# A change to a kernel

A Trainium2 kernel in raw Bass. Each change is traced through the code before it is run; then its result is given, and at the end why.

## The inputs

From the reference program:

~~~python
D_MODEL = 1024
BATCH = 1
SEQ = 512
DEPTH = 1
CHUNK = 64
Q_BLOCK = 128
MLA_HEADS = 8
MLA_NOPE = 64
MLA_ROPE = 32
MLA_QK = MLA_NOPE + MLA_ROPE
MLA_V = 64
Q_LORA = 256
KV_LORA = 128
ROPE_BASE = 10000.0
CA_HEADS = 8
CA_HEAD_DIM = 64
LEFT_CHUNKS = 8
BAND = (LEFT_CHUNKS + 1) * CHUNK
MAX_REL = 256
MLA_WIDTH = MLA_HEADS * MLA_V
CA_WIDTH = CA_HEADS * CA_HEAD_DIM
IN_WIDTHS = (Q_LORA, KV_LORA, MLA_ROPE, CA_WIDTH, CA_WIDTH, CA_WIDTH, D_MODEL, D_MODEL)
IN_WIDTH = Q_LORA + KV_LORA + MLA_ROPE + 3 * CA_WIDTH + 2 * D_MODEL
N_GROUPS = 4
EXPERTS_PER_GROUP = 8
N_EXPERTS = N_GROUPS * EXPERTS_PER_GROUP
TOP_K = 2
EXPERT_FF = 256
NORM_EPS = 1e-6
NEG_INF = -1e30
N_MOD = 6
D_MIX = 2 * D_MODEL
D_ATT = D_MIX // 2
ATT_HEAD_DIM = 64
ATT_HEADS = D_ATT // ATT_HEAD_DIM
ATT_STEPS = 128
DILATIONS = (1, 4, 16)
D_SSM = D_MIX - D_ATT
SSM_HEAD_DIM = 64
SSM_HEADS = D_SSM // SSM_HEAD_DIM
SSM_GROUPS = 2
SSM_STATE = 128
CONV_WIDTH = 4
CHUNK_2 = 128
NORM_EPS_2 = 1e-5
def setup_inputs(seed=0):
    out = dict(first_inputs(seed))
    for name, value in second_inputs(seed + 1).items():
        if name != "x":
            out[name + "_2"] = value
    return out
def setup_inputs(seed=0):
    import zlib
    import numpy as np
    out = dict(_drawn_inputs(seed))
    spreads = {}
    factors = {'g_mix': 3.245,
     'g_q': 8.0,
     'g_kv': 3.425,
     'b_re': 11.138,
     'conv_b_2': 3.549,
     'ln_b_2': 2.675,
     'b_rg': 5.2,
     'g_ffn': 2.872}
    for name, (base, spread) in spreads.items():
        noise = np.random.default_rng([zlib.crc32(name.encode()), seed]).standard_normal(out[name].shape)
        drawn = base * np.exp(spread * noise) if base else spread * noise
        out[name] = __import__('jax').numpy.asarray(drawn.astype(out[name].dtype))
    for name, factor in factors.items():
        out[name] = (out[name] * factor).astype(out[name].dtype)
    return out
~~~

## The kernel

This version passes the check below. Parts that the changes do not touch are left out, as marked.

~~~python
from contextlib import ExitStack
import numpy as np
import concourse.bass as bass
from concourse import mybir
F32 = mybir.dt.float32
F32R = mybir.dt.float32r
I32 = mybir.dt.int32
ALU = mybir.AluOpType
ACT = mybir.ActivationFunctionType
AX_X = mybir.AxisListType.X
P = 128
T = 512
TT = T // P
D = 1024
KT = D // P
# ... lines 16 to 39 left out
V_NAMES = [("c", 8), ("b_ada", 48), ("g_mix", 8), ("g_ffn", 8), ("g_final", 8), ("g_q", 2), ("g_kv", 1),
           ("conv_w", 48), ("conv_b", 12), ("att_g", 8), ("ssm_g", 8), ("ln_g", 8), ("ln_b", 8),
# ... lines 42 to 50 left out
C2 = float(np.float32(np.float32((TWO_PI - C1) * 2 ** 22).astype(np.int64) // 4096 * 4096) / 2 ** 22)
C3 = float(TWO_PI - C1 - C2)
ROUND = 12582912.0
def build(nc, xT_d, vec_d, rows_d, pos_d, rel_d, wr_d, wdt_d, pre_d, moe_d, post_d, out_d):
    ctx = ExitStack()
    with ctx:
# ... lines 57 to 64 left out
        ring, ring_r = region("ring", [P, PAIR_TILES, D])
        RA = sb("RA", [P, KT, T])
        RB, RBr = region("RB", [P, KT, T])
        RC, RCr = region("RC", [P, KT, T])
        RD, RDr = region("RD", [P, KT, T])
# ... lines 70 to 74 left out
        PQ = sb("PQ", [P, 4, T])
        PB, SQ = PQ[:, 0:2, :], PQ[:, 2:4, :]
        PTB = sb("PTB", [P, 2, T])
        OTK = sb("OTK", [P, 2, T])
        RINV = sb("RINV", [P, T])
        MASK = sb("MASK", [P, T])
        ident = sb("ident", [P, P])
        ones = sb("ones", [P, P])
# ... lines 83 to 85 left out
        small = sb("small", [P, 256])
        w_r = sb("w_r", [P, KT, 64])
        wdt = w_r[:, :, 36:52]
# ... lines 89 to 92 left out
        ps = [ctx.enter_context(nc.psum_tensor(f"ps{i}", [P, T], F32)) for i in range(8)]
        ext_d = nc.dram_tensor("ext_scratch", [HG, 640], F32, kind="Internal").ap()
        exp_d = nc.dram_tensor("expert_rows", [ZERO_ROW + P, D], F32, kind="Internal").ap()
        mod = small[:, 8:56]
        A1 = small[:, 56:64]
        A2 = small[:, 64:72]
        gt1h = small[:, 72:80]
        rowsum = small[:, 80:96]
        rsinv = small[:, 96:112]
        eps1 = small[:, 112:113]
        eps2 = small[:, 113:114]
        cnt = small[:, 114:118]
        rcol = small[:, 114:118]
        aneg = small[:, 120:136]
        tok_w = small[:, 144:152].rearrange("p (j t) -> p j t", j=2)
        tok_row = small[:, 152:160].bitcast(I32)
        slot_w = small[:, 160:162]
        strip_sum = small[:, 180:196]
        half_sum = small[:, 196:232]
        rinv_c = small[:, 232:236]
        late_w = small[:, 164:180].rearrange("p (t e) -> p t e", t=TT)
        ada_rows = [RF[:, 4, :], RF[:, 5, :], RC[:, 4, :]]
        def ada_cols(g, at):
            n = len(ADA_GROUPS[g])
            return at[:, 0:4 * n].rearrange("p (b j) -> p j b", j=n)
        def ada_mods(g, at):
            return at.rearrange("p (j b) -> p j b", b=4)
        def nmax(n, s):
            i = 140 + n % 2 * 2 + s
            return small[:, i:i + 1]
        def sums(n, s):
            i = n // 4 % 2 * 8 + T_ORDER[n % 4] * 2 + s
            return rowsum[:, i:i + 1]
        def pair_sums(tile, pair):
            return tile[:, pair % 2 * 8:pair % 2 * 8 + 8]
        def probs(n):
# ... lines 129 to 134 stand in the diff
        cosT, sinT = PB[:, 0, :], PB[:, 1, :]
        qlT, kvT, krT = RH[:, 0:2, :], RH[:, 2, :], RH[:, 3, :]
        qnT, kvnT = RH[:, 4:6, :], RH[:, 6, :]
        qbT, kbT = RC[:, 0:4, :], RC[:, 4:8, :]
        vb, va = RF[:, 0:4, :], RF[:, 4:8, :]
        oaT, obT = RH[:, 0:4, :], RH[:, 4:8, :]
        RBf = RB[:, :, :].rearrange("p a b -> p (a b)")
        RCf = RC[:, :, :].rearrange("p a b -> p (a b)")
        w_r_in = RCf[:, 0:288].rearrange("p (k n) -> p k n", k=KT)
        wdt_in = RCf[:, 288:416].rearrange("p (k n) -> p k n", k=KT)
        REf = RE[:, :, :].rearrange("p a b -> p (a b)")
        RFf = RF[:, :, :].rearrange("p a b -> p (a b)")
        RDf = RD[:, :, :].rearrange("p a b -> p (a b)")
        RHf = RH[:, :, :].rearrange("p a b -> p (a b)")
        RGf = RG[:, :, :].rearrange("p a b -> p (a b)")
        h2_hi, h2_lo = (r.rearrange("p (t a) c -> p t (a c)", t=TT) for r in (RCr, RGr))
        h2_raw = RGf.rearrange("p (t d) -> p t d", t=TT)
        posm = RBf[:, 0:(MAXPASS * N_EXP + 1) * TT]
        sg = RBf[:, 1040:1552].rearrange("p (a x) -> p a x", a=2)
        hid = MASK[:, :].rearrange("p (a f) -> p a f", a=2)
        hidT = RINV[:, :].rearrange("p (a f s) -> p a f s", a=2, f=2)
        pos0 = RBf[:, 1552:1552 + N_EXP * TT].rearrange("p (t e) -> p t e", t=TT)
# ... lines 157 to 170 left out
        d_col = small[:, 240:248]
# ... lines 172 to 179 left out
        cs_rows = w_r[:, :, :].rearrange("p k n -> p (k n)")[:, 0:P]
# ... lines 181 to 230 left out
        acc = sem("acc")
# ... lines 232 to 281 left out
        mixp = sem("mixp")
# ... lines 283 to 298 left out
        s_out = sem("ssm_out")
        rsum_ok = sem("rsum_ok")
        ln_ok = sem("ln_ok")
        r_ok = sem("r_ok")
        mod_h = sem("mod_h")
        delta_ok = sem("delta_ok")
        cen_ok = sem("cen_ok")
        mu_full = sem("mu_full")
        d_ok = sem("d_ok")
# ... lines 308 to 310 left out
        def V(name, i=0, n=1):
            return vec[:, V_AT[name] + i:V_AT[name] + i + n]
# ... lines 313 to 337 left out
        def used(m):
            if M_V <= m < M_G:
                return acc, PE_V[(m - M_V) // 2] + 2
            if M_V2 <= m < M_XBC:
                return acc, PE_Q2 + 16 + (m - M_V2) // 2 * 2 + 2
            if M_Z <= m < M_OUT:
                return acc, z_tile(m - M_Z) + 1
            for first, e in ((M_XBC, PE_XBC), (M_Q2, PE_Q2), (M_O, PE_O)):
                if first <= m < M_OUT:
                    return acc, e + m - first + 1
            if m >= M_OUT:
                i, last = divmod(m - M_OUT, 2)
                return (acc, PE_OUT + i + 1) if last else (half_used, i + 1)
            return (acc, PE_S1 + m + 1) if m < M_G else (g_used, m - M_G + 1)
# ... lines 352 to 364 left out
        def moe_tile(d, u=None, half=None):
# ... lines 366 to 368 left out
            return both[:, u * D + half * T:u * D + half * T + T]
# ... lines 370 to 411 left out
        def bank(e):
            if PE_XT <= e < PE_BT:
                return ps[e - PE_XT]
            return ps[(e - PE_Q2) % 4] if PE_Q2 <= e < PE_OT2 else ps[6 + e % 2]
# ... lines 416 to 422 left out
        def group_ops(g):
# ... lines 424 to 426 left out
            if g == 1:
                return (lambda h, t: RD[:, h, t * P:(t + 1) * P], lambda h, w: RE[:, h, 0:w],
                        lambda h, j: va[:, j, h * 64:h * 64 + 64], lambda h: MASK[:, :])
            o = (g - 2) * HG
            return (lambda h, t: half(RC, h + o)[:, t * P:(t + 1) * P], lambda h, w: half(RD, h + o)[:, 0:w],
# ... lines 432 to 442 left out
        def _(sp):
# ... lines 444 to 462 left out
            for a in (0, 4):
                sp.dma_start(RA[:, a:a + 4, :],
# ... lines 465 to 494 left out
            sp.wait_ge(acc, PE_O + 6)
            load_pair(4)
            load_pair(5)
            sp.wait_ge(acc, PE_O + KT)
# ... lines 499 to 505 left out
            sp.wait_ge(acc, PE_H + 8)
# ... lines 507 to 512 left out
            with sp.Fori(0, n_over) as q:
                at = sp.value_load(units[0:1, 1, bass.ds(q, 1)], min_val=0, max_val=N_EXP - 1)
                for j in range(PAIR_LOADS):
                    if j % 2 == 0:
                        sp.wait_ge(moe_used, N_CUT + j // 2 + 1 - PASS + q * PASS)
                    sp.dma_start(moe_tile(j // 2)[:, j % 2 * D:j % 2 * D + D],
# ... lines 519 to 533 left out
            for k in range(KT):
                sp.wait_ge(fin_ok, k + 1)
                sp.dma_start(out_d[k * P:(k + 1) * P, :], RC[:, k, :]).then_inc(out_done, 16)
            sp.wait_ge(out_done, 16 * KT)
        @block.tensor
        def _(pe):
# ... lines 540 to 552 left out
            def column(e, w, x, free=None):
                free_bank(e)
                k_n = free or KT
                for k in range(k_n):
                    last = mm(bank(e)[:, :], w[:, k * P:(k + 1) * P], x(k), start=(k == 0), stop=(k == k_n - 1))
                last.then_inc(acc, 1)
# ... lines 559 to 569 left out
            def split_column(e, m, x, ready=None):
                free_bank(e)
                split_tile(bank(e)[:, :], m, x, ready=ready).then_inc(acc, 1)
            def split_two(e, m, x, ready, between=None):
# ... lines 574 to 577 left out
                for k in range(KT):
                    pe.wait_ge(*ready(k))
                    w = slice(k * P, (k + 1) * P)
                    for i in range(2):
                        out = bank(e + i)[:, :]
# ... lines 583 to 585 left out
                        if k == KT - 1:
                            last.then_inc(acc, 1)
# ... lines 588 to 591 left out
            def split_pair_tok(e, m, x):
                xh, xl = x
                pe.wait_ge(w_split, m + 2)
                for t in range(TT):
                    if t % 2 == 0:
                        free_bank(e + t // 2)
                    out = bank(e + t // 2)[:, t % 2 * 256:t % 2 * 256 + 256]
# ... lines 599 to 604 left out
                    if t % 2:
                        last.then_inc(acc, 1)
            def stats(at, n, b, ks=None):
                for k in ks or range(n):
                    pe.wait_ge(sq_ready, at + k + 1)
                    mm(ps[b][:, :], ones[:, :], SQ[:, (at + k) % 2, :], start=(k == 0),
                       stop=(k == n - 1)).then_inc(sq_used, 1)
            def stats_summed(at, n, b):
                pe.wait_ge(sq_used, at + n - 2)
                mm(ps[b][:, :], ones[:, :], SQ[:, 1, :], start=True, stop=False).then_inc(sq_used, 1)
                pe.wait_ge(sq_ready, at + n)
                mm(ps[b][:, :], ones[:, :], SQ[:, 0, :], start=False, stop=True).then_inc(sq_used, 1)
# ... lines 617 to 638 left out
            def attend(groups):
# ... lines 640 to 656 left out
                def turn(n):
                    t = place(n)[2]
                    for s in range(2):
# ... lines 660 to 662 left out
                        for j in range(t + 1):
                            last = nc.tensor.transpose(ps[4 + s][:, j * P:(j + 1) * P],
                                                       probs(n)[:, s, j * P:(j + 1) * P], ident[:, :])
# ... lines 666 to 678 left out
                def spread(pair):
# ... lines 680 to 682 left out
                    for t in range(TT):
                        last = nc.tensor.transpose(ps[7][:, t * P:(t + 1) * P], RINV[:, t * P:(t + 1) * P], ident[:, :])
# ... lines 685 to 687 left out
                if first == 0:
                    pe.wait_ge(mod_ok, 2)
                    pe.wait_ge(w_small, 32)
                    for k in range(KT):
                        last = mm(ps[7][:, 0:36], mod[:, 24 + k:25 + k].to_broadcast([P, P]), w_r[:, k, 0:36],
# ... lines 693 to 725 left out
            def up(e, pairs):
                free_bank(e)
                for n, (w, x) in enumerate(pairs):
                    for i, (a, b) in enumerate(((0, 0), (0, 1), (1, 0))):
                        last = mm(bank(e)[:, :], w[a], x[b], start=(n == i == 0), stop=(n == len(pairs) - 1 and i == 2))
                last.then_inc(acc, 1)
# ... lines 732 to 781 left out
            for k in range(KT):
                pe.wait_ge(h_ok, k + 1)
                s = k % 2
                last = mm(ps[0][64 * s:64 * s + 64, :], w_r[:, k, :], hT(k), start=(k < 2), stop=(k >= KT - 2))
            last.then_inc(lg_raw, 1)
            pe.wait_ge(rinv_ok, 4)
            for t in range(TT):
                last = mm(ps[4][:, 64 + t:65 + t], RINV[:, t * P:(t + 1) * P], ident[:, 0:1], start=True, stop=True)
            last.then_inc(col_full, 1)
            for i in range(KT):
# ... lines 792 to 799 left out
                for c in range(4):
                    last = nc.tensor.transpose(bank(e)[:, c * P:(c + 1) * P], hT(hf * 4 + c)[:, t * P:(t + 1) * P],
                                               ident[:, :])
                last.then_inc(acc, 1)
            pe.wait_ge(mask_ok, 1)
            mm(ps[3][:, 0:P], upper[:, :], chosen[:, :, :].rearrange("p t e -> p (t e)"), start=True, stop=False)
            mm(ps[3][:, N_EXP:P], ones[:, :], earlier[:, :, :].rearrange("p t e -> p (t e)"), start=False,
               stop=True).then_inc(pos_full, 1)
            for t in range(TT):
                last = mm(ps[4][:, 0:N_EXP], ones[:, :], chosen[:, t, :], start=(t == 0), stop=(t == TT - 1))
# ... lines 810 to 867 left out
            def turn_hidden(p, q=0):
                pe.wait_ge(hid_done, p + 1 + q)
                for f in range(2):
                    last = nc.tensor.transpose(ps[2 + p % 2][:, f * P:(f + 1) * P], hid[:, p % 2, f * P:(f + 1) * P],
                                               ident[:, :])
# ... lines 873 to 931 left out
            for u in range(2):
                for t in range(TT):
                    last = nc.tensor.transpose(ps[u][:, t * P:(t + 1) * P], OHr[:, 1, t, u * P:(u + 1) * P].bitcast(F32), ident[:, :])
# ... lines 935 to 941 left out
            def feature_rows(k):
# ... lines 943 to 948 left out
                for t in range(TT):
                    mm(out[:, t * P:(t + 1) * P], top_rows[1][:, t, k * P:(k + 1) * P], ident[:, :], start=(t == 0),
# ... lines 951 to 956 left out
            xT = lambda k: RA[:, k, :]
# ... lines 958 to 962 left out
            for a in range(2):
                mm(ps[4][:, :], ones[:, :], RC[:, a, :], start=(a == 0), stop=(a == 1)).then_inc(sq_used, KT // 2)
            for i in range(2, 8):
                split_column(PE_Q2 + i, M_Q2 + i, x2)
            for t in range(TT):
                last = mm(ps[5][:, t:t + 1], RINV[:, t * P:(t + 1) * P], ident[:, 0:1], start=True, stop=True)
# ... lines 969 to 995 left out
            for i in range(8):
# ... lines 997 to 999 left out
                for c in range(4):
                    last = nc.tensor.transpose(bank(e)[:, c * P:(c + 1) * P],
                                               RG[:, hf * 4 + c, t * P:(t + 1) * P], ident[:, :])
                last.then_inc(acc, 1)
# ... lines 1004 to 1007 left out
            mm(ps[1][:, 64:128], ones[:, :], adt_all, start=True, stop=True)
# ... lines 1009 to 1014 left out
            for g in range(2):
                e = PE_BT + g
                free_bank(e)
                for t in range(TT):
                    last = nc.tensor.transpose(bank(e)[:, t * P:(t + 1) * P], RF[:, g, t * P:(t + 1) * P], ident[:, :])
                last.then_inc(acc, 1)
            def spread_sums(c, qs):
                if 4 * c + qs[1] >= 2:
                    pe.wait_ge(dd_ok, 4 * c + qs[1] - 1)
                for h in range(4):
                    for q in qs:
                        half_rows = slice(64 * (q % 2), 64 * (q % 2) + 64)
                        row = 64 * (q % 2) + 16 * c + 4 * q + h
                        last = mm(ps[2 + q % 2][:, h * P:(h + 1) * P],
                                  ident[half_rows, row:row + 1].to_broadcast([64, P]), cs_rows[half_rows, :],
# ... lines 1030 to 1046 left out
            for c in range(TT):
                if c > 0:
# ... lines 1049 to 1055 left out
                    for k in range(KT):
                        mm(ps[4 + k // 4][:, k % 4 * P:k % 4 * P + P], y_off[:, 2 * k:2 * k + 2, :], ident[:, :],
# ... lines 1058 to 1076 left out
            stats_summed(ST_AT, KT, 2)
            for i in range(Z_BEHIND, 16):
                gate_tile(i)
            parts = (two(RHr, REr), two(RFr, RGr))
            for i in range(KT):
                e = PE_OUT + i
                if i == KT - 1:
                    pe.wait_ge(rsum_ok, KT - 3)
                    mm(ps[4][:, :], ones[:, :], SQ[:, 1, :], start=True, stop=True).then_inc(mu_full, 1)
                for last in range(2):
                    m = M_OUT + 2 * i + last
                    s = OUT_ORDER[m - M_OUT][1]
                    if s == 0:
                        free_bank(e)
                    elif i >= 2:
                        pe.wait_ge(s_out, i - 1)
                    ready = None
                    if i == 0:
                        ready = (lambda k: (s_lo, k + 1)) if s else (lambda k: (x_lo, 16 + k + 1))
                    out = ps[i % 2] if s else bank(e)
                    split_tile(out[:, :], m, parts[s], ready=ready).then_inc(*((acc, 1) if last else (half_used, 1)))
                    if i == 0 and last:
# ... lines 1099 to 1110 stand in the diff
            return ap.rearrange("p (a b) -> p a b", a=4)
        def blocks(ap):
            return ap.rearrange("p (t c) -> p t c", t=TT)
        def backwards(ap):
            return blocks(ap)[:, :, ::-1]
        def s1_dst(i):
            b = bank(PE_S1 + i)
            if i < 2:
                return [(qlT[:, i, :], b[:, :])], 1.0
            if i == 2:
                return [(kvT, b[:, :])], 1.0
            if i == 3:
                return [(krT, b[:, :])], 1.0
            if i < 8:
                return [(backwards(qbT[:, i - 4, :]), blocks(b[:, :]))], 0.125
            if i < 12:
                return [(kbT[:, i - 8, :], b[:, :])], 1.0
            raise ValueError(i)
        def heads_out(k):
            return blocks(RH[:, k, :]) if k < PAIRS else backwards(RH[:, k, :])
        def halves(ap):
            return ap.rearrange("p (a b) -> p a b", a=2)
        def v_dst(e, j):
            return [(vb[:, j % 2 * 2:j % 2 * 2 + 2, j // 2 * 256:j // 2 * 256 + 256], halves(bank(e)[:, :]))], 1.0
        def u_dst(c):
            b = bank(PE_U + c)
            if c < 4:
                return [(RD[0:64, 2 * c, :], b[0:64, :]), (RD[64:128, 2 * c + 1, :], b[64:128, :])], MLA_SCALE
# ... lines 1139 to 1144 left out
        def q2_dst(i):
            b = bank(PE_Q2 + i)
            if i < 8:
                return RC[:, i, :], b[:, :], 0.125
            return RD[:, i - 8, :], b[:, :], 1.0
        def v2_dst(i, a):
            j = i - 16
            return v2[:, j % 2 * 2 + a, j // 2 * 256:j // 2 * 256 + 256], bank(PE_Q2 + i)[:, a * 256:a * 256 + 256]
        @block.scalar
        def _(act):
# ... lines 1155 to 1160 left out
            def evict(e, what):
                pairs, scale = what
                act.wait_ge(acc, e + 1)
                for dst, src in pairs:
                    ins = A(dst, src, ACT.Copy, scale=scale)
                ins.then_inc(ev[e % 2], 1)
            def norm(idx, at, n, b, src, ready, eps):
                for k in range(n):
# ... lines 1169 to 1171 left out
                    A(SQ[:, (at + k) % 2, :], src(k), ACT.Square).then_inc(sq_ready, 1)
                root(idx, at, n, b, eps)
            def square(at, k, src):
                act.wait_ge(sq_used, at + max(k - 1, 0))
                A(SQ[:, 0 if k else 1, :], src, ACT.Square).then_inc(sq_ready, 1)
            def root(idx, at, n, b, eps):
# ... lines 1178 to 1180 left out
                link(A(RINV[:, :], ps[b][:, :], ACT.Ln, scale=1.0 / (n * P), bias=eps))
                A(RINV[:, :], RINV[:, :], ACT.Exp, scale=-0.5).then_inc(rinv_ok, 1)
# ... lines 1183 to 1227 left out
            A(cpad[:, :, ADA_WIDE - 1], V("c", 0, 8), ACT.Silu).then_inc(cact_ok, 1)
            act.wait_ge(x_in, 32)
            for k in range(KT):
                square(ST_H1, k, RA[:, k, :])
# ... lines 1232 to 1236 left out
            for k in range(KT):
                act.wait_ge(mod_h, k + 1)
                A(RBr[:, k, :], RD[:, k, :], ACT.Identity, bias=mod[:, k:k + 1]).then_inc(x_hi, 1)
# ... lines 1240 to 1292 left out
            for k in range(KT):
                x1_ready(k)
                square(ST_H2, k, RA[:, k, :])
# ... lines 1296 to 1298 left out
            for i in range(KT):
                e = PE_H + i
                t, feat = i // 2, slice(i % 2 * T, i % 2 * T + T)
                act.wait_ge(acc, e + 1)
                A(h2_hi[:, t, feat], bank(e)[:, :], ACT.Copy, scale=rinv_c[:, t:t + 1])
                A(h2_raw[:, t, feat], bank(e)[:, :], ACT.Copy, scale=rinv_c[:, t:t + 1]).then_inc(ev[i % 2], 1)
# ... lines 1305 to 1317 left out
            def downs(p, used_at, q=0, rows=P):
# ... lines 1319 to 1323 left out
                A(Z[0:rows, p % 2, T:D], ps[5][0:rows, :], ACT.Copy).then_inc(z_ev, 1)
# ... lines 1325 to 1356 left out
            def downs_split(p, used_at, q):
# ... lines 1358 to 1361 left out
                A(late_z[:, u, 0, T:D], ps[5][:, :], ACT.Copy, scale=slot_w[:, u:u + 1]).then_inc(late_hi, 1)
# ... lines 1363 to 1373 left out
            for k in range(KT):
                act.wait_ge(x1_ok, KT + k + 1)
                A(RBr[:, k, :], RA[:, k, :], ACT.Copy, scale=V("g_final", k)).then_inc(x_hi, 1)
                A(RC[:, k, :], RA[:, k, :], ACT.Square).then_inc(sq_ready, 1)
# ... lines 1378 to 1380 left out
            for i in range(24):
                if i < 22:
                    hi(M_Q2 + i + 4)
                if i >= 16:
                    act.wait_ge(col_ok, 1)
                    act.wait_ge(acc, PE_Q2 + i + 1)
                    if i < 18:
                        act.wait_ge(ev[i % 2], (PE_Q2 + i) // 2)
                    for a in range(2):
                        dst, src = v2_dst(i, a)
                        t = i % 2 * 2 + a
                        ins = A(dst, src, ACT.Copy, scale=rcol[:, t:t + 1])
                    ins.then_inc(ev[i % 2], 1)
            def x_hi_parts(ks):
                for k in ks:
                    A(RCr[:, k, :], RA[:, k, :], ACT.Copy).then_inc(x_hi, 1)
# ... lines 1397 to 1402 left out
            def x_turned(i):
                e = PE_XT + i
                evict(e, ([(RHf[:, (i // 2) * D + T:(i // 2) * D + D], bank(e)[:, :])], 1.0))
            for i in range(13):
                if i < 12:
# ... lines 1408 to 1411 left out
                    if i == 10:
# ... lines 1413 to 1415 left out
                        A(tmp_t[:, :, :], tmp_t[:, :, :], ACT.Ln, bias=ones[:, 0:1]).then_inc(sp2, 1)
                    if i >= 2:
                        act.wait_ge(conv_ok, i - 1)
                    act.wait_ge(acc, PE_XBC + i + 1)
                    ins = A(convbuf[i % 2][:, 3:T + 3], bank(PE_XBC + i)[:, :], ACT.Copy)
# ... lines 1421 to 1429 left out
            def gate_out(i):
                e = z_tile(i)
                if i >= 4:
                    act.wait_ge(mixp, i - 3)
                act.wait_ge(acc, e + 1)
                A(zbuf(i), bank(e)[:, :], ACT.Silu).then_inc(ev[e % 2], 1)
            def gated(i):
                act.wait_ge(mixp, i + 1)
                if i < KT:
                    square(ST_AT, i, RB[:, i, :])
                else:
                    k = i - KT
                    square(ST_SS, k, RG[:, k, :])
                    A(RFr[:, k, :], RG[:, k, :], ACT.Copy, scale=V("ssm_g", k)).then_inc(s_hi, 1)
# ... lines 1444 to 1447 left out
            evict(PE_BT + 1, ([(b_tok[:, 1, :, :], quad(bank(PE_BT + 1)[:, :]))], 1.0))
# ... lines 1449 to 1467 left out
            hi(M_Z + 11)
            gate_out(9)
            gated(7)
            root(5, ST_AT, KT, 2, eps2)
            def mix_parts(dst, src, ks):
                for k in ks:
                    act.wait_ge(mixn, k + 1)
                    A(dst[:, k, :], src[:, k, :], ACT.Copy).then_inc(x_hi, 1)
            for i in range(Z_BEHIND, 16):
                hi(M_Z + i + 2)
                gate_out(i)
                if i == Z_BEHIND:
                    gated(i - 2)
                gated(i - 1)
                if i < Z_BEHIND + 4:
                    j = 2 * (i - Z_BEHIND)
                    mix_parts(RHr, RB, (j, j + 1))
            gated(15)
            hi(M_OUT + 2)
            root(6, ST_SS, KT, 3, eps2)
            for m in range(M_OUT + 3, M_OUT + 2 * KT):
# ... lines 1489 to 1494 stand in the diff
            A(SQ[:, 1, :], SQ[:, 0, :], ACT.Square).then_inc(sq_ready, 1)
            act.wait_ge(sq_used, ST_VAR + KT)
            act.wait_ge(rinv_used, 7)
            link(A(RINV[:, :], SQ[:, 1, :], ACT.Ln, bias=eps2))
            A(RINV[:, :], RINV[:, :], ACT.Exp, scale=-0.5).then_inc(rinv_ok, 1)
            for k in range(KT):
                act.wait_ge(ln_ok, k + 1)
                A(RC[:, k, :], RC[:, k, :], ACT.Identity, bias=V("ln_b", k)).then_inc(fin_ok, 1)
        @block.vector
        def _(dve):
            v = nc.vector
            links = [0]
            def link(ins):
                links[0] += 1
                ins.then_inc(dve_c, 1)
                dve.wait_ge(dve_c, links[0])
            def evict(e, what):
                pairs, scale = what
                dve.wait_ge(acc, e + 1)
                for dst, src in pairs:
                    ins = v.tensor_scalar(dst, src, scale, None, ALU.mult) if scale != 1.0 else v.tensor_copy(dst, src)
                ins.then_inc(ev[e % 2], 1)
            def lo(m):
                dve.wait_ge(w_hi, m + 1)
                v.tensor_tensor(remainder(m), arrival(m)[2], part(m).bitcast(F32), ALU.subtract).then_inc(w_split, 1)
            def sq_add(at, k):
                dve.wait_ge(sq_ready, at + k + 1)
                v.tensor_tensor(SQ[:, 1, :], SQ[:, 1, :], SQ[:, 0, :], ALU.add).then_inc(sq_used, 1)
# ... lines 1523 to 1573 left out
            def angles(quarter, dst):
                posf, ang, turns, red = OTK[:, 1, :], SB[:, 0, :], SB[:, 1, :], PB[:, 0, :]
                if quarter == 0.0:
                    dve.wait_ge(pos_in, 16)
                    link(v.tensor_copy(posf, OTK[:, 0, :].bitcast(I32)))
                    link(v.tensor_scalar(ang, posf, V("inv"), None, ALU.mult))
                link(v.tensor_scalar(turns, ang, float(1 / TWO_PI), quarter, ALU.mult, ALU.add))
                link(v.tensor_scalar(turns, turns, ROUND, None, ALU.add))
                link(v.tensor_scalar(turns, turns, ROUND, None, ALU.subtract))
# ... lines 1583 to 1594 left out
            link(v.tensor_tensor(ada_mods(0, mod[:, 0:16]), ada_cols(0, ps[0]), ada_mods(0, V("b_ada", 0, 16)), ALU.add))
            link(v.scalar_tensor_tensor(A1, mod[:, 8:16], 1.0, V("g_mix", 0, 8), ALU.add, ALU.mult))
            dve.wait_ge(rinv_ok, 1)
            def h_rest(k):
                dve.wait_ge(x_hi, k + 1)
                v.scalar_tensor_tensor(RGr[:, k, :], RD[:, k, :], mod[:, k:k + 1], RBr[:, k, :].bitcast(F32),
                                       ALU.add, ALU.subtract).then_inc(h_lo, 1)
            for k in range(KT):
                v.scalar_tensor_tensor(RD[:, k, :], RA[:, k, :], A1[:, k:k + 1], RINV[:, :], ALU.mult,
# ... lines 1604 to 1609 left out
            for i in range(12):
                lo(i + 2)
                if i == 1:
                    dve.wait_ge(w_small, 32)
                    v.tensor_copy(w_r[:, :, 0:36], w_r_in)
# ... lines 1615 to 1619 left out
                if i == 7:
# ... lines 1621 to 1623 left out
                    link(v.tensor_scalar(sinT, sinT, V("sign"), None, ALU.mult))
# ... lines 1625 to 1631 left out
                if i == 8:
                    dve.wait_ge(rinv_ok, 2)
                    dve.wait_ge(ev[1], 1)
                    for k in range(2):
                        v.scalar_tensor_tensor(qnT[:, k, :], qlT[:, k, :], V("g_q", k), RINV[:, :], ALU.mult,
# ... lines 1637 to 1639 left out
                if i == 10:
                    dve.wait_ge(rinv_ok, 3)
                    v.scalar_tensor_tensor(kvnT, kvT, V("g_kv"), RINV[:, :], ALU.mult, ALU.mult).then_inc(lat_n, 1)
# ... lines 1643 to 1645 left out
            def u_lo(k):
                dve.wait_ge(u_hi, k + 1)
                if k < 3:
                    v.tensor_tensor(RHr[:, 4 + k, :], RH[:, 4 + k, :], RHr[:, k, :].bitcast(F32), ALU.subtract).then_inc(u_split, 1)
                else:
                    high, low = u_parts(k - 3)
                    v.tensor_tensor(low, ring[:, 1 + k, :], high.bitcast(F32), ALU.subtract).then_inc(u_split, 1)
# ... lines 1653 to 1659 left out
            v.tensor_tensor(ada_mods(1, mod[:, 16:40]), ada_cols(1, ps[1]), ada_mods(1, V("b_ada", 16, 24)),
                            ALU.add).then_inc(mod_ok, 2)
            dve.wait_ge(mod_ok, 2)
            link(v.scalar_tensor_tensor(A2, mod[:, 32:40], 1.0, V("g_ffn", 0, 8), ALU.add, ALU.mult))
# ... lines 1664 to 1666 left out
            for r in range(2):
# ... lines 1668 to 1671 left out
                for h in range(4):
                    hh, o = 4 * r + h, 64 if h % 2 == 0 else 32
                    ins = v.tensor_tensor(RD[o:o + 32, hh, :], SB[32 * h:32 * h + 32, 0, :],
# ... lines 1675 to 1680 left out
            for k in range(KT):
# ... lines 1682 to 1684 left out
                v.tensor_tensor(blocks(RFr[:, k, :]), heads_out(k), blocks(REr[:, k, :].bitcast(F32)),
                                ALU.subtract).then_inc(oab_lo, 1)
            for i in range(KT):
# ... lines 1688 to 1698 left out
                v.tensor_tensor(RHr[:, i, :], SB[:, i % 2, :], RDr[:, i, :].bitcast(F32),
                                ALU.subtract).then_inc(g_done, 1)
            for i in range(KT):
# ... lines 1702 to 1706 left out
                dve.wait_ge(acc, e + 1)
                v.scalar_tensor_tensor(RA[:, i, :], bank(e)[:, :], gt1h[:, i:i + 1], RA[:, i, :], ALU.mult,
# ... lines 1709 to 1713 left out
                v.tensor_scalar(RB[:, i, :], RA[:, i, :], A2[:, i:i + 1], None, ALU.mult).then_inc(h_ok, 1)
# ... lines 1715 to 1717 left out
            link(v.tensor_tensor(ada_mods(2, mod[:, 40:48]), ada_cols(2, ps[5]), ada_mods(2, V("b_ada", 40, 8)), ALU.add))
# ... lines 1719 to 1723 left out
            v.tensor_tensor(PTB[:, 0, :], ps[0][:, :], RINV[:, :], ALU.mult).then_inc(heads_sb, 1)
# ... lines 1725 to 1731 left out
            def first_max(src, n, top, oh, index):
                link(v.tensor_reduce(top, src, AX_X, ALU.max))
                c = r3(256, n)
                link(v.tensor_tensor(c, src, top.unsqueeze(2).to_broadcast([P, TT, n]), ALU.is_equal))
# ... lines 1736 to 1758 left out
            link(v.tensor_tensor(lane(0, 16).rearrange("p (t n) -> p t n", t=TT), L[:, :, 0:4],
                                 gmax.unsqueeze(2).to_broadcast([P, TT, 4]), ALU.subtract))
            v.tensor_tensor(lane(16, 4), top2, top1, ALU.subtract).then_inc(sp1, 1)
# ... lines 1762 to 1772 left out
            for t in range(TT):
                dve.wait_ge(ev[0], PE_H // 2 + t + 1)
                dve.wait_ge(ev[1], PE_H // 2 + t + 1)
                v.tensor_tensor(h2_lo[:, t, :], h2_raw[:, t, :], h2_hi[:, t, :].bitcast(F32),
                                ALU.subtract).then_inc(h2t_ok, 1)
# ... lines 1778 to 1796 left out
            def overflow_units():
# ... lines 1798 to 1805 left out
                link(v.tensor_tensor(pre64, incl64, pre64, ALU.subtract))
                link(v.tensor_scalar(cnt[0:1, 0:1], incl64[0:1, N_EXP - 1:N_EXP], 1.0 / SLOTS, 1.0, ALU.mult, ALU.max))
                link(v.tensor_copy(nqi[0:1, 0:1], cnt[0:1, 0:1]))
                link(v.tensor_scalar(u64, iota64[0:1, 0:16], float(SLOTS), None, ALU.mult))
# ... lines 1810 to 1815 left out
                link(v.tensor_tensor(unit, u64, done_u, ALU.subtract))
                link(v.scalar_tensor_tensor(unit, unit, N_EXP / SLOTS, exp_u, ALU.mult, ALU.add))
                link(v.tensor_scalar(unit, unit, float(N_EXP - MAXPASS * N_EXP), None, ALU.add))
                link(v.tensor_tensor(unit, unit, valid, ALU.mult))
                link(v.tensor_scalar(units[0:1, 0, 0:16], unit, float(MAXPASS * N_EXP), None, ALU.add))
# ... lines 1821 to 1826 left out
            def token_rows():
# ... lines 1828 to 1845 left out
                link(v.tensor_scalar(first, first, 64.0, float(SLOTS), ALU.add, ALU.mult))
                link(v.tensor_scalar(base, base, float(SURPLUS_ROW - SLOTS), None, ALU.add))
                link(v.tensor_tensor(base, base, first, ALU.subtract))
# ... lines 1849 to 1851 left out
                link(v.tensor_tensor(kept, kept, later, ALU.subtract))
# ... lines 1853 to 1856 left out
                link(v.tensor_scalar(base, posn, -1.0, float(ZERO_ROW + 1), ALU.mult, ALU.add))
# ... lines 1858 to 1912 left out
            def late_rest(p, hf):
# ... lines 1914 to 1916 left out
                v.scalar_tensor_tensor(late_z[:, u, 1, x], ps[4 + hf][:, :], slot_w[:, u:u + 1],
                                       late_z[:, u, 0, x].bitcast(F32), ALU.mult, ALU.subtract).then_inc(z_ev, 1)
# ... lines 1919 to 1928 left out
            for k in range(KT + 1):
                if k < KT:
                    dve.wait_ge(yt_full, k + 1)
                    v.scalar_tensor_tensor(RA[:, k, :], ps[Y_BANKS[k]][:, :], mod[:, 40 + k:41 + k], RA[:, k, :], ALU.mult,
# ... lines 1933 to 1935 left out
                if k:
                    dve.wait_ge(x_hi, KT + k)
                    v.scalar_tensor_tensor(RFr[:, k - 1, :], RA[:, k - 1, :], V("g_final", k - 1),
                                           RBr[:, k - 1, :].bitcast(F32), ALU.mult, ALU.subtract).then_inc(x_lo, 1)
            dve.wait_ge(sq_ready, ST_F + KT)
            v.tensor_tensor(RC[:, 0:4, :], RC[:, 0:4, :], RC[:, 4:8, :], ALU.add).then_inc(sum_ok, 1)
            dve.wait_ge(sum_ok, 1)
            v.tensor_tensor(RC[:, 0:2, :], RC[:, 0:2, :], RC[:, 2:4, :], ALU.add).then_inc(sum_ok, 1)
            lo(M_Q2 + 2)
            lo(M_Q2 + 3)
            def scaled(i):
                dst, src, scale = q2_dst(i)
                dve.wait_ge(acc, PE_Q2 + i + 1)
                v.scalar_tensor_tensor(dst, src, scale, RINV[:, :], ALU.mult, ALU.mult).then_inc(ev[i % 2], 1)
# ... lines 1950 to 1962 left out
            def logarithm():
                link(v.tensor_scalar(lnm, df, 0.0, NEG, ALU.is_equal, ALU.mult))
                link(v.tensor_scalar(RH[:, 3, :], df, 2.0, float(np.log(2.0)), ALU.is_equal, ALU.mult))
                link(v.tensor_scalar(RH[:, 4, :], df, 3.0, float(np.log(3.0)), ALU.is_equal, ALU.mult))
# ... lines 1967 to 1970 left out
            for i in range(24):
# ... lines 1972 to 1976 left out
                if i == 4:
                    dve.wait_ge(delta_ok, 1)
# ... lines 1979 to 1990 left out
                if i >= 16:
                    k = i - 16
                    v.scalar_tensor_tensor(RA[:, k, :], RA[:, k, :], V("g_final", k), RINV[:, :], ALU.mult, ALU.mult)
# ... lines 1994 to 1996 left out
            def x_rest(ks):
                for k in ks:
                    dve.wait_ge(x_hi, 16 + k + 1)
                    v.tensor_tensor(RDr[:, k, :], RA[:, k, :], RCr[:, k, :].bitcast(F32), ALU.subtract).then_inc(x_lo, 1)
# ... lines 2001 to 2005 left out
            def x_turned(i):
                e = PE_XT + i
                evict(e, ([(RHf[:, (i // 2) * D:(i // 2) * D + T], bank(e)[:, :])], 1.0))
            for i in range(12):
# ... lines 2010 to 2026 left out
                link(v.tensor_scalar(tile, buf[:, 0:T], V("conv_w", 4 * i), V("conv_b", i), ALU.mult, ALU.add))
                for w in range(1, 4):
                    ins = v.scalar_tensor_tensor(tile, buf[:, w:w + T], V("conv_w", 4 * i + w), tile, ALU.mult, ALU.add)
# ... lines 2030 to 2038 left out
            link(v.tensor_tensor(tmp_t, tot_t, cs_t, ALU.subtract))
            dve.sem_inc(cs_ok, 1)
            evict(PE_BT, ([(b_tok[:, 0, :, :], quad(bank(PE_BT)[:, :]))], 1.0))
# ... lines 2042 to 2045 left out
            def differences(c, qs):
                for q in qs:
                    dve.wait_ge(csb_full, 4 * c + q + 1)
                    for h in range(4):
                        ins = v.tensor_scalar(decay[:, 4 * q + h, :], ps[2 + q % 2][:, h * P:(h + 1) * P],
                                              cs_t[:, c, 4 * q + h:4 * q + h + 1], 0.0, ALU.subtract, ALU.min)
# ... lines 2052 to 2104 left out
            def state_rest(k):
                dve.wait_ge(s_hi, k + 1)
                v.scalar_tensor_tensor(RGr[:, k, :], RG[:, k, :], V("ssm_g", k), RFr[:, k, :].bitcast(F32), ALU.mult,
                                       ALU.subtract).then_inc(s_lo, 1)
# ... lines 2109 to 2113 left out
            for i in range(Z_BEHIND, 16):
                lo(M_Z + i + 2)
                if i < Z_BEHIND + 4:
                    for k in (2 * (i - Z_BEHIND), 2 * (i - Z_BEHIND) + 1):
                        v.scalar_tensor_tensor(RB[:, k, :], RB[:, k, :], V("att_g", k), RINV[:, :], ALU.mult,
# ... lines 2119 to 2123 left out
                if Z_BEHIND < i <= Z_BEHIND + 4:
                    for k in (2 * (i - Z_BEHIND - 1), 2 * (i - Z_BEHIND - 1) + 1):
                        dve.wait_ge(x_hi, 24 + k + 1)
                        v.tensor_tensor(REr[:, k, :], RB[:, k, :], RHr[:, k, :].bitcast(F32),
                                        ALU.subtract).then_inc(x_lo, 1)
# ... lines 2129 to 2131 left out
            dve.wait_ge(rinv_ok, 7)
            def state_out(i):
                dve.wait_ge(*((acc, PE_OUT + 1) if i == 0 else (half_used, i + 1)))
                link(v.tensor_tensor(PB[:, i % 2, :], ps[i % 2][:, :], RINV[:, :], ALU.mult))
                dve.sem_inc(s_out, 1)
            def centre(k):
                v.scalar_tensor_tensor(RC[:, k, :], ps[4][:, :], -1.0 / (D - 2 * P), RA[:, k, :], ALU.mult,
                                       ALU.add).then_inc(cen_ok, 1)
            for i in range(KT):
                e = PE_OUT + i
                if i + 1 < KT:
                    lo(M_OUT + 2 * i + 3)
                    if i + 2 < KT:
                        lo(M_OUT + 2 * i + 4)
                if 2 <= i < KT - 1:
                    first = RA[:, 0, :] if i == 2 else SQ[:, 1, :]
                    if i > 2:
                        dve.wait_ge(rsum_ok, i - 2)
                    v.tensor_tensor(SQ[:, 1, :], first, RA[:, i - 1, :], ALU.add).then_inc(rsum_ok, 1)
                if i == KT - 1:
                    dve.wait_ge(mu_full, 1)
                    for k in range(KT - 1):
# ... lines 2154 to 2180 stand in the diff
                                       ALU.mult).then_inc(ln_ok, 1)
        @block.gpsimd
        def _(pool):
            g = nc.gpsimd
            links = [0]
            def link(ins):
                links[0] += 1
                ins.then_inc(pool_c, 1)
                pool.wait_ge(pool_c, links[0])
            link(g.memset(ones[:, :], 1.0))
            link(g.memset(ident[:, :], 0.0))
            link(g.memset(cpad[:, :, :], 0.0))
            g.memset(eps1, EPS1)
            g.memset(eps2, EPS2)
            link(g.affine_select(out=ident[:, :], in_=ident[:, :], compare_op=ALU.not_equal, fill=1.0, base=0,
                                 pattern=[[-1, P]], channel_multiplier=1))
            link(g.affine_select(out=upper[:, :], in_=ones[:, :], compare_op=ALU.is_ge, fill=0.0, base=0,
                                 pattern=[[1, P]], channel_multiplier=-1))
            link(g.tensor_tensor(strip_sum, ident[:, 0:16], ident[:, 32:48], ALU.add))
            link(g.tensor_tensor(strip_sum, strip_sum, ident[:, 64:80], ALU.add))
            link(g.tensor_tensor(strip_sum, strip_sum, ident[:, 96:112], ALU.add))
            pool.sem_inc(consts, 1)
            g.memset(w_r[:, :, 52:64], 0.0)
            g.tensor_tensor(half_sum, ident[:, 0:36], ident[:, 64:100], ALU.add)
# ... lines 2205 to 2211 left out
            g.tensor_tensor(remainder(1), arrival(1)[2], part(1).bitcast(F32), ALU.subtract).then_inc(w_split, 1)
# ... lines 2213 to 2216 left out
            g.memset(RD[96:128, 0:8:2, :], 0.0)
            link(g.memset(RD[0:32, 1:8:2, :], 0.0))
# ... lines 2219 to 2222 left out
            def widen(pair):
# ... lines 2224 to 2226 left out
                g.tensor_copy(RINV[:, :].rearrange("p (a b) -> p a b", a=8),
                              pair_sums(rsinv, pair).unsqueeze(2).to_broadcast([P, 8, 64])).then_inc(rs_wide, 1)
            pool.wait_ge(sq_used, ST_H2)
            link(g.memset(SQ[:, :, :], 0.0))
            for i in range(MAX_OVER + 1):
                g.dma_start(exp_d[SURPLUS_ROW + i * P:SURPLUS_ROW + (i + 1) * P, :],
                            SQ[:, :, :].rearrange("p a b -> p (a b)")).then_inc(zero_out, 16)
# ... lines 2234 to 2249 left out
            g.iota(OTK[:, 0, :].bitcast(I32), [[-1, T]], base=2 * T - P, channel_multiplier=1).then_inc(delta_ok, 1)
            pool.wait_ge(lnm_ok, 1)
            for h in range(2 * HG):
# ... lines 2253 to 2256 left out
                link(g.tensor_scalar(RG[:, h % HG, :], delta, -float(2.0 ** (-8.0 * (h + 1) / 16)), None, ALU.mult))
# ... lines 2258 to 2276 left out
                if c > 0:
                    pool.wait_ge(st_full, c)
                g.tensor_tensor(xgd, xg_tok[:, c, :, :], dte_t[:, c, :].unsqueeze(2).to_broadcast([P, SSM_H, SSM_P]),
                                ALU.mult).then_inc(xgd_ok, 1)
            def product(i):
                e = z_tile(i)
                tile = RB[:, i, :] if i < KT else RG[:, i - KT, :]
                pool.wait_ge(ev[e % 2], e // 2 + 1)
                g.tensor_tensor(tile, tile, zbuf(i), ALU.mult).then_inc(mixp, 1)
            pool.wait_ge(cb_ok, 1)
            for c in range(TT):
                if c == 2:
                    pool.wait_ge(cb_ok, 2)
                decays(c, (0, 1))
                product(2 * c)
                if c < TT - 1:
                    keys(c)
                decays(c, (2, 3))
                product(2 * c + 1)
                if c + 1 < TT:
                    scaled(c + 1)
# ... lines 2298 to 2303 stand in the diff
                    pool.wait_ge(sq_used, ST_VAR + k - 1)
                g.tensor_tensor(RB[:, 0, :], RB[:, 0, :], RB[:, k, :], ALU.add).then_inc(sq_used, 1)
            pool.wait_ge(d_ok, 1)
            pool.wait_ge(sq_ready, ST_VAR + KT)
            for k in range(KT - 2, KT):
                g.tensor_tensor(RC[:, k, :], RC[:, k, :], SQ[:, 0, :], ALU.subtract).then_inc(mixp, 1)
def _tiles(w):
    m = w.shape[1] // P
    return w.reshape(KT, P, m, P).transpose(2, 1, 0, 3).reshape(m, P, D)
def _cols(v):
    return v.reshape(-1, P).T
def kernel(**inputs):
    import concourse.bacc as bacc
    from concourse.bass_utils import run_bass_kernel_spmd as run
    a = {k: np.ascontiguousarray(v) for k, v in inputs.items()}
    w_in = a["w_in"][0]
    swap = np.r_[16:32, 0:16]
    kr = 384 + np.arange(32)
    kr_cols = np.r_[kr, kr[swap], kr, kr[swap]]
    s1 = _tiles(np.concatenate([w_in[:, 0:384], w_in[:, kr_cols], w_in[:, 416:1952]], 1))
    ada = _tiles(a["w_ada"][0])
    uq = a["w_uq"][0]
    head = np.arange(8)[:, None] * 96
    nope = (head + np.arange(64)).reshape(4, P)
    rope_a = (head + 64 + np.arange(32)).reshape(2, P)
    rope_b = (head + 64 + swap).reshape(2, P)
    uq_cols = np.concatenate([nope, rope_a[0:1], rope_b[0:1], rope_a[1:2], rope_b[1:2]]).reshape(-1)
    uq_t = uq[:, uq_cols].reshape(2, P, 2, 4, P).transpose(2, 1, 3, 0, 4).reshape(2, P, D)
    ukv = np.concatenate([a["w_uk"][0], a["w_uv"][0]], 1)[None]
    ga, gb = _tiles(w_in[:, 1952:2976]), _tiles(w_in[:, 2976:4000])
    oab = _tiles(np.concatenate([a["w_oa"][0], a["w_ob"][0]], 0))
# ... lines 2335 to 2343 left out
    moe = np.concatenate([gu.reshape(N_EXP, 4, P, D), a["w_down"][0].reshape(N_EXP, 2, P, D)], 1)
    moe = moe.reshape(-1, P, D)
    w2 = a["w_in_2"][0]
    out2 = a["w_out_2"][0]
    pair = np.stack([_tiles(out2[0:D]), _tiles(out2[D:2 * D])], 1).reshape(-1, P, D)
# ... lines 2349 to 2352 left out
    parts = {"c": _cols(a["c"][0]), "b_ada": _cols(a["b_ada"][0]), "g_mix": _cols(a["g_mix"][0]),
# ... lines 2354 to 2357 left out
             "ssm_g": _cols(a["ssm_norm_g_2"][0]), "ln_g": _cols(a["ln_g_2"][0]), "ln_b": _cols(a["ln_b_2"][0]),
# ... lines 2359 to 2370 left out
    args.append(nc.dram_tensor("outT", (D, T), F32, kind="ExternalOutput").ap())
# ... lines 2372 to 2374 left out
~~~

## The check

Each version is built for the chip and then run in the instruction-level simulator with its race detector on. The run must end, and the outputs must be finite and agree with the reference within bounds. A version can fail by a data race, a semaphore race, a deadlock, NaN or inf, wrong values, a read of memory that it has not written, or a refusal by the build. The simulator fills memory that was never written with NaN and refuses most reads of bytes that still belong to an earlier tile.

## Change 1, to the kernel above

~~~diff
--- before.py
+++ after.py
@@ -129,6 +129,10 @@
             return (SB, PB)[n % 2]
         def turned_probs(n):
             return (PTB, OTK)[n % 2]
+        TURNED = (0, 1, 2)
+        MOVED_BANKS = (0, 3, 1)
+        minus_d = w_r[:, :, :].rearrange("p k n -> p (k n)")[:, 0:P]
+        g_moved = small[:, 248:256]
         def zbuf(i):
             return (SB, PB)[i % 4 // 2][:, i % 2, :]
         ext_row = PTB[0:HG, :, :].rearrange("p a b -> p (a b)")[:, 0:640]
@@ -1099,12 +1103,19 @@
                         stats_summed(ST_SS, KT, 3)
             pe.wait_ge(cen_ok, KT - 1)
             mm(ps[2][:, :], ones[:, :], RC[:, KT - 2, :], start=True, stop=False)
+            pe.wait_ge(s_out, KT)
+            pe.wait_ge(delta_ok, 2)
+            for b, k in zip(MOVED_BANKS, TURNED):
+                mm(ps[b][:, :], minus_d, RC[:, k, :], start=True, stop=False)
+                mm(ps[b][:, :], ones[:, :], RC[:, KT - 2, :], start=False, stop=False)
             pe.wait_ge(sq_used, ST_VAR + KT - 2)
             mm(ps[5][:, :], ones[:, :], RB[:, 0, :], start=True, stop=False)
             pe.wait_ge(cen_ok, KT)
             mm(ps[2][:, :], ones[:, :], RC[:, KT - 1, :], start=False, stop=True).then_inc(mu_full, 1)
             pe.wait_ge(sq_ready, ST_VAR + KT)
             mm(ps[5][:, :], ones[:, :], RB[:, KT - 1, :], start=False, stop=True).then_inc(sq_used, 1)
+            for b in MOVED_BANKS:
+                mm(ps[b][:, :], ones[:, :], RC[:, KT - 1, :], start=False, stop=True).then_inc(mu_full, 1)
         def tok_dst(view, t, hf):
             return view[:, t, hf * T:(hf + 1) * T]
         def quad(ap):
@@ -1489,6 +1500,8 @@
                 hi(m)
             act.wait_ge(x_lo, 16 + KT)
             for k in range(KT):
+                if k == KT - 1:
+                    nc.scalar.preload_act_table_set("natural_log_exp_and_others")
                 act.wait_ge(cen_ok, k + 1)
                 A(RB[:, k, :], RC[:, k, :], ACT.Square).then_inc(sq_ready, 1)
             act.wait_ge(d_ok, 1)
@@ -2154,27 +2167,39 @@
                         centre(k)
                 state_out(i)
                 link(v.scalar_tensor_tensor(RA[:, i, :], RA[:, i, :], ALPHA, PB[:, i % 2, :], ALU.mult, ALU.add))
+                if i == KT - 1:
+                    v.scalar_tensor_tensor(RA[:, i, :], ps[4][:, :], -1.0 / (D - 2 * P), RA[:, i, :], ALU.mult,
+                                           ALU.add).then_inc(r_ok, 1)
+                    dve.wait_ge(r_ok, i + 1)
+                    dve.wait_ge(acc, e + 1)
+                    v.tensor_tensor(RC[:, i, :], RA[:, i, :], bank(e)[:, :], ALU.add).then_inc(cen_ok, 1)
+                    continue
                 dve.wait_ge(acc, e + 1)
                 v.tensor_tensor(RA[:, i, :], RA[:, i, :], bank(e)[:, :], ALU.add).then_inc(r_ok, 1)
                 dve.wait_ge(r_ok, i + 1)
                 dve.sem_inc(ev[e % 2], 1)
             dve.sem_inc(rinv_used, 1)
-            centre(KT - 1)
             dve.wait_ge(mu_full, 2)
             v.tensor_scalar(SQ[:, 0, :], ps[2][:, :], 1.0 / D, None, ALU.mult).then_inc(d_ok, 1)
             dve.wait_ge(d_ok, 1)
             def moved(k):
                 v.tensor_tensor(RC[:, k, :], RC[:, k, :], SQ[:, 0, :], ALU.subtract).then_inc(d_ok, 1)
-            moved(0)
+            moved(KT - 5)
             dve.wait_ge(sq_ready, ST_VAR + KT + 1)
             dve.wait_ge(sq_used, ST_VAR + KT - 1)
             v.scalar_tensor_tensor(SQ[:, 1, :], ps[5][:, :], 1.0 / D, SQ[:, 1, :], ALU.mult,
                                    ALU.subtract).then_inc(sq_used, 1)
-            for k in range(1, KT - 2):
+            for k in range(KT - 4, KT - 2):
                 moved(k)
-            dve.wait_ge(d_ok, KT - 1)
             dve.wait_ge(rinv_ok, 8)
             for k in range(KT):
+                if k in TURNED:
+                    dve.wait_ge(mu_full, 3 + k)
+                    v.scalar_tensor_tensor(RC[:, k, :], ps[MOVED_BANKS[k]][:, :], g_moved[:, k:k + 1], RINV[:, :], ALU.mult,
+                                           ALU.mult).then_inc(ln_ok, 1)
+                    continue
+                if k == len(TURNED):
+                    dve.wait_ge(d_ok, KT - 1 - len(TURNED))
                 if k >= KT - 2:
                     dve.wait_ge(mixp, 16 + k - KT + 3)
                 v.scalar_tensor_tensor(RC[:, k, :], RC[:, k, :], V("ln_g", k), RINV[:, :], ALU.mult,
@@ -2298,6 +2323,8 @@
             pool.wait_ge(yd_ok, TT)
             for i in range(KT, 16):
                 product(i)
+            g.tensor_scalar(g_moved, V("ln_g", 0, 8), -1.0 / D, None, ALU.mult)
+            g.tensor_scalar(minus_d, ident[:, :], -float(D), None, ALU.mult).then_inc(delta_ok, 1)
             for k in range(1, KT - 1):
                 pool.wait_ge(sq_ready, ST_VAR + k + 1)
                 if k > 1:
~~~

### Trace

1. The hunks in order.
 - Names: `TURNED`, `MOVED_BANKS = (0, 3, 1)`, `minus_d` on the first 128 floats per partition of `w_r`, and `g_moved` on `small[:, 248:256]`.
 - PE tail: waits on `s_out` 8 and `delta_ok` 2, six opening matmuls into ps[0], ps[3], ps[1] that read RC[0..2] and RC[6], and three closing matmuls that read RC[7] and bump `mu_full`.
 - ACT: `preload_act_table_set` before the last Square.
 - DVE: at i = 7, RA[7] is centred first and RC[7] is made by the add; `centre(KT - 1)` goes. `moved` now covers k = 3, 4, 5. Tiles 0..2 are scaled straight from PSUM with `g_moved`.
 - Pool: two `tensor_scalar` writes, `g_moved` and `minus_d`, the second raising `delta_ok`.

2. Is the arithmetic right? `SQ[:, 1, :]` sums RA[0] to RA[5] (i = 2 adds RA[1], i = 3 adds RA[2], i = 6 adds RA[5]), so ps[4] holds the total of 768 features and `-1/(D - 2P)` centres on their mean. The centred tiles 0..5 then sum to zero, and the remaining mean is d = (sum RC[6] + sum RC[7])/1024. A moved bank gets -1024·RC[k] + 1024·d; times `g_moved` = -ln_g/1024 this is ln_g·(RC[k] - d). `minus_d` is diagonal, so the transposed stationary operand changes nothing. The values agree.

3. PSUM banks. Is ps[0], ps[3] or ps[1] still being read when its opening matmul starts? `out = ps[i % 2] if s` makes ps[0] and ps[1] the state halves; `state_out(6)` reads ps[0] and `state_out(7)` reads ps[1]. Each is linked before `dve.sem_inc(s_out, 1)`, so `pe.wait_ge(s_out, KT)` covers both. ps[3] is read by ACT in `root(6, ST_SS, KT, 3, eps2)`, whose linked Ln precedes `rinv_ok` 7, which DVE awaits before any `state_out`. The same `s_out` wait covers it. Each open group (ps[0], ps[1], ps[2], ps[3], ps[5]) has its own bank, so no `first_mm` clears another's bits.

4. Can the new PE waits hang? At i = 7 DVE waits `mu_full` 1 (raised within PE's output loop), centres tiles 0..6, then waits `half_used` 8, which that loop has already issued. So `s_out` reaches 8 without anything from PE's tail. `delta_ok` gets 1 from the iota and 1 from `minus_d`, whose Pool instruction stands after `product(15)` and before the RB adds. PE's later `sq_used` wait comes from those adds, which do not depend on PE's new matmuls. No cycle.

5. New operands on Pool. `minus_d` aliases `cs_rows`, read by PE in `spread_sums`. Those reads feed `csb_full`, then DVE's `differences`; Pool has gone through all `decays` and `pool.wait_ge(yd_ok, TT)`, though the interiors are left out. `g_moved` has no increment of its own, but each Q7 core serves its own 16 partitions in order and `minus_d` comes after it; DVE reaches it through `delta_ok`, PE and `mu_full`. Whether columns 248 to 255 of `small` are used elsewhere lies in omitted lines.

6. DVE at i = 7. RA[7] is linked, rewritten from ps[4], `r_ok` reaches 8 and is waited for, then `acc, e + 1` precedes the read of the bank. One PSUM input each time, which is legal. The `continue` drops `ev[e % 2]` for the last output; no printed user follows. `cen_ok` reaches 8 once.

7. Counters. `mu_full`: 1 from ps[4], 2 from ps[2], then 3, 4, 5 for banks 0, 3, 1, matching `3 + k` for k = 0, 1, 2. `d_ok`: 1 for SQ[0], then moved(3), moved(4), moved(5) give 4, and the wait is KT - 1 - 3 = 4. RC[3] is written by `moved(KT - 5)` before the `sq_ready` wait; but `mu_full` 2 follows PE's wait on `sq_used` ST_VAR + 6, whose six Pool adds followed Square 0..6. Closed.

8. Who writes RC[7] while the three closing matmuls read it? PE's order is:
 `mm(ps[2]... RC[:, KT - 1, :] ...).then_inc(mu_full, 1)` raising 2;
 `pe.wait_ge(sq_ready, ST_VAR + KT)`;
 the ps[5] matmul;
 then `mm(ps[b][:, :], ones[:, :], RC[:, KT - 1, :], ...)` for banks 0, 3, 1.
 Pool ends with `pool.wait_ge(d_ok, 1)`, `pool.wait_ge(sq_ready, ST_VAR + KT)`, and `g.tensor_tensor(RC[:, k, :], RC[:, k, :], SQ[:, 0, :], ALU.subtract)` for k = 6, 7.
 `d_ok` 1 comes from DVE after `mu_full` 2 only, that is after the ps[2] matmul. `sq_ready` comes from ACT. Neither follows the three new reads. Before the change, PE's last read of RC[7] was the one that raises `mu_full` 2, so the wait sufficed; now three reads lie beyond it.

9. Does another wait put Pool's k = 7 write after them? Pool waits for nothing else between: the RB adds' `sq_ready` and `sq_used` waits come earlier in time than the closing matmuls. `mu_full` 3 to 5 is awaited only by DVE. PE does not wait on anything that would make it run earlier than Pool. Both sides are released by the same `sq_ready` value, plus one short DVE `tensor_scalar` for Pool. PE then has the ps[5] matmul and three 512-column fp32 matmuls to run, while Pool does one tile (k = 6) and starts on RC[7]; overlap is plausible in time too. The Trainium skill's architecture page says engines are independent and only semaphores order them. A bank whose matmul ran late would also sum RC[7] - d.

10. The same question for RC[6]: its PE reads all precede the matmul that raises `mu_full` 2, and PE matmuls complete in order, so Pool's k = 6 write is ordered. RC[0..2]: DVE rewrites them after `mu_full` 3 + k, behind all their matmul reads; ACT's Squares are behind `rinv_ok` 8. The preload sits before a Square, which the Trainium skill's ScalarE page supports only loosely as filler of every set; no fault found there.

11. Weighing: counts, banks and algebra hold. The one fault is the write-after-read on RC[:, 7, :] between Pool's subtraction and PE's three closing matmuls, ordered by no printed semaphore on any schedule. The forecast is that the race detector reports it before any output comparison.

Verdict before the run: it fails with a data race (chance of passing: 5 in 100).

### Result

The version failed with a data race.

~~~text
RaceCondition: Single-core race (core 0)
WRITE(RC) without proper synchronization with prior op READ(RC) which is PE instruction #5491, but this WRITE is only synchronized with PE instructions through #5487.
Prior Instruction I-7487 :  PE Matmult out=[dt.float32@ps1_set:[[512, 128], [1, 512]]] in=[dt.float32@RC_set+3584:[[4096, 128], [1, 512]], dt.float32@ones_set:[[128, 128], [1, 128]]] start_tensor_calc=False stop_tensor_calc=True tile_size=(128, 128) tile_position=(0, 0)  update:S[mu_full]++1
Current Instruction I-11872 :  PL TensorTensor out=[dt.float32@RC_set+3584:[[4096, 128], [1, 512]]] in=[dt.float32@RC_set+3584:[[4096, 128], [1, 512]], dt.float32@PQ_set+1024:[[2048, 128], [1, 512]]] op=AluOpType.subtract  update:S[mixp]++1
~~~

## Trying a fix

Step 8 found this fault. The earlier READ is PE's closing matmul into ps1, the last of MOVED_BANKS, at RC+3584, which is RC[:, 7, :]. The current WRITE is Pool's k = 7 subtraction, ordered only through #5487, while the read is #5491. Pool needs mu_full 5.

~~~diff
--- before.py
+++ after.py
@@ -2334,4 +2334,6 @@
             pool.wait_ge(sq_ready, ST_VAR + KT)
             for k in range(KT - 2, KT):
+                if k == KT - 1:
+                    pool.wait_ge(mu_full, 2 + len(TURNED))
                 g.tensor_tensor(RC[:, k, :], RC[:, k, :], SQ[:, 0, :], ALU.subtract).then_inc(mixp, 1)
 def _tiles(w):
~~~

The count 2 + len(TURNED) is 5, raised by the ps1 matmul, the last PE read of RC[:, 7, :]. PE reaches it through ACT's sq_ready without needing Pool's final subtractions, so no cycle forms. DVE still gets mixp 18 afterwards. The new wait adds no increment. Remaining risks are a left-out use of small[:, 248:256] or of the w_r alias, and a second fault behind the reported race; both look modest. Chance of passing: 87 in 100.

The patched version passed the check.

The run confirms that with Pool held at `mu_full` 5 before k = 7 the check reports no fault; the patched version was not run on a chip. The patch cures the fault and orders no more than this write needs. It gives up the overlap of Pool's k = 7 subtraction with the closing matmuls. DVE could instead subtract tile 7 itself, behind its own wait for `mu_full` 5; this was not tried.

## Why change 1 failed

The rule: a write, in place or not, must be ordered after every earlier read of the same bytes by another engine. It comes from the message, and from the skill's architecture page: engines run independently unless a semaphore orders them. In the passing kernel the ps[2] matmul was PE's last read of the tile, so the wait for `d_ok` protected it. A chip can be harmed, since PE could sum RC[7] already reduced by d (not run).

The trace in hindsight. Steps 8 and 9 decided it, and they hold. The recounts of `mu_full` (5), `d_ok` (4), `cen_ok` (8) and `r_ok` (8) in steps 6 and 7 agree with the code, as do the six RB adds. Step 5 rested on left-out lines for the decay interiors and for other uses of `small[:, 248:256]`; step 10 left the preload loosely supported. The patched version keeps the aliased `minus_d`, `g_moved` and the preload unchanged and passed, so the simulator raises nothing against those doubts; a chip remains untested on them.

To carry over. When a change adds later reads of a buffer on one engine, find every write on another engine that comes later in the program and touches the same bytes, and check that its waits order it after the last new read, not only after the read that used to be last.
